# A change to a kernel

A Trainium2 kernel in raw Bass. Each change is traced through the code before it is run; then its result is given, and at the end why.

## The inputs

From the reference program:

~~~python
D_MODEL = 1024
BATCH = 1
SEQ = 256
DEPTH = 1
DEC_BATCH = 1
DEC_SEQ = 1024
PAST_LEN = 128
D_MIX = D_MODEL
POOL_WIDTH = D_MIX // 2
POOL_WINDOWS = (2, 4, 8, 16)
POOL_GROUP = POOL_WIDTH // len(POOL_WINDOWS)
MLSTM_WIDTH = D_MIX - POOL_WIDTH
MLSTM_HEADS = 4
MLSTM_HEAD_DIM = MLSTM_WIDTH // MLSTM_HEADS
CHUNK = 128
N_GATE_COLS = 4 * MLSTM_HEADS
OFF_POOL = 0
OFF_Q = OFF_POOL + POOL_WIDTH
OFF_K = OFF_Q + MLSTM_WIDTH
OFF_V = OFF_K + MLSTM_WIDTH
OFF_O = OFF_V + MLSTM_WIDTH
OFF_G = OFF_O + MLSTM_WIDTH
P_IN = OFF_G + N_GATE_COLS
N_GROUPS = 4
EXPERTS_PER_GROUP = 8
N_EXPERTS = N_GROUPS * EXPERTS_PER_GROUP
TOP_K_INNER = 2
D_EXPERT = D_MODEL // 2
MOE_BLOCK = 128
EPS = 1e-6
kernel_name = "hymba_pool_mlstm_hmoe_encoder"
_drawn_inputs = setup_inputs
def setup_inputs(seed: int = 0) -> dict:
    key = jax.random.key(seed)
    ks = jax.random.split(key, 20)
    f32 = jnp.float32
    nrm = lambda k, shape, s: jax.random.normal(k, shape, f32) * s
    H = MLSTM_HEADS
    i_bias = nrm(ks[6], (DEPTH, 2 * H), 0.1)
    f_bias = jnp.tile(jnp.linspace(3.0, 6.0, H, dtype=f32), 2)[None, :] + nrm(ks[7], (DEPTH, 2 * H), 0.1)
    return {
        "x_prompt": nrm(ks[0], (BATCH, SEQ, D_MODEL), 1.0),
        "x_sample": nrm(ks[1], (DEC_BATCH, DEC_SEQ, D_MODEL), 1.0),
        "norm1_g": 1.0 + nrm(ks[2], (DEPTH, D_MODEL), 0.05),
        "w_in": nrm(ks[3], (DEPTH, D_MODEL, P_IN), D_MODEL ** -0.5),
        "pool_w": nrm(ks[4], (DEPTH, len(POOL_WINDOWS), POOL_GROUP, POOL_GROUP), POOL_GROUP ** -0.5),
        "pool_scale": 1.0 + nrm(ks[5], (DEPTH, POOL_WIDTH), 0.1),
        "gate_b": jnp.concatenate([i_bias, f_bias], axis=-1),
        "head_norm_g": 1.0 + nrm(ks[8], (DEPTH, MLSTM_WIDTH), 0.05),
        "w_out": nrm(ks[9], (DEPTH, D_MIX, D_MODEL), D_MIX ** -0.5),
        "norm2_g": 1.0 + nrm(ks[10], (DEPTH, D_MODEL), 0.05),
        "router_group_w": nrm(ks[11], (DEPTH, D_MODEL, N_GROUPS), D_MODEL ** -0.5),
        "router_group_b": nrm(ks[12], (DEPTH, N_GROUPS), 0.01),
        "router_expert_w": nrm(ks[13], (DEPTH, D_MODEL, N_GROUPS, EXPERTS_PER_GROUP), D_MODEL ** -0.5),
        "router_expert_b": nrm(ks[14], (DEPTH, N_GROUPS, EXPERTS_PER_GROUP), 0.01),
        "expert_w_gate": nrm(ks[15], (DEPTH, N_EXPERTS, D_MODEL, D_EXPERT), D_MODEL ** -0.5),
        "expert_w_up": nrm(ks[16], (DEPTH, N_EXPERTS, D_MODEL, D_EXPERT), D_MODEL ** -0.5),
        "expert_w_down": nrm(ks[17], (DEPTH, N_EXPERTS, D_EXPERT, D_MODEL), D_EXPERT ** -0.5),
        "final_norm_g": 1.0 + nrm(ks[18], (D_MODEL,), 0.05),
    }
def setup_inputs(seed=0):
    import zlib
    import numpy as np
    out = dict(_drawn_inputs(seed))
    spreads = {}
    factors = {'router_group_b': 3.399, 'router_expert_b': 3.554}
    for name, (base, spread) in spreads.items():
        noise = np.random.default_rng([zlib.crc32(name.encode()), seed]).standard_normal(out[name].shape)
        drawn = base * np.exp(spread * noise) if base else spread * noise
        out[name] = __import__('jax').numpy.asarray(drawn.astype(out[name].dtype))
    for name, factor in factors.items():
        out[name] = (out[name] * factor).astype(out[name].dtype)
    return out
~~~

## The kernel

This version passes the check below. Parts that the changes do not touch are left out, as marked.

~~~python
from contextlib import ExitStack
import numpy as np
import concourse.bass as bass
from concourse import mybir
F32 = mybir.dt.float32
F32R = mybir.dt.float32r
BF16 = mybir.dt.bfloat16
I32 = mybir.dt.int32
ALU = mybir.AluOpType
ACT = mybir.ActivationFunctionType
AX = mybir.AxisListType
P = 128
KB = 1024
EPS = 1e-6
MASKED = -1e30
def build(nc, x_prompt, x_sample, norm1_g, w_in, pool_w, pool_scale, gate_b, head_norm_g, w_out,
# ... lines 17 to 20 left out
    T = S0 + S1
    NT = T // P
    C0 = S0 // P
    KD = D // P
    NG = pool_w.shape[1]
    WINDOWS = (2, 4, 8, 16)
    H = head_norm_g.shape[1] // P
# ... lines 28 to 30 left out
    E = GR * EPG
    F = expert_w_gate.shape[3]
    KF = F // P
    NL = GR + E
    CAP = T
    SEGS = [(0, 512), (512, 512), (1024, 256)]
    assert (NT, KD, NG, H, KF, E) == (10, 8, 4, 4, 4, 32) and D == 1024
    xn2_dram = nc.dram_tensor("xn2_scratch", (T, D), F32).ap()
    y_dram = nc.dram_tensor("expert_rows", (2 * T + P, D), F32).ap()
# ... lines 40 to 45 stand in the diff
    top = [base]
    def at(name, off, shape, dt):
        return nc.alloc_sbuf_tensor_at(name, shape, dt, offset=off)
    def const(name, shape, dt=F32):
        size = int(np.prod(shape[1:])) * (2 if dt == BF16 else 4)
        off = top[0]
# ... lines 52 to 59 stand in the diff
    edge = const("edge", [P, NG, 16])
    wpool = const("wpool", [P, NG, P])
# ... lines 62 to 72 left out
    cols = const("cols", [P, NT, 3, 8])
    decay = const("decay", [P, 8, NT])
# ... lines 75 to 83 stand in the diff
    mlast = const("mlast", [64, NT])
    rgs = const("rgs", [P, NT, GR])
# ... lines 86 to 90 left out
    X0 = R0
    xT_hi = at("xT_hi", X0, [P, KD, T], F32R)
    xT_lo = at("xT_lo", X0 + 40 * KB, [P, KD, T], F32R)
    W0 = X0 + 80 * KB
# ... lines 95 to 97 left out
    Q0 = W0 + 40 * KB
    qT = at("qT", Q0, [P, H, T], F32)
    kT = at("kT", Q0 + 20 * KB, [P, H, T], F32)
# ... lines 101 to 111 left out
    g_i, g_f, g_e, g_b, g_m = (at(n, A0 + 5 * KB * i, [64, T], F32)
                               for i, n in enumerate(("g_i", "g_f", "g_e", "g_b", "g_m")))
    V0 = Q0 + 40 * KB + 4 * NT * H * (P + 1)
    ev = at("ev", V0, [P, 4, 512], F32)
    END = V0 + 8 * KB
    assert END <= nc.sbuf_usable_end, (END, nc.sbuf_usable_end, R0)
# ... lines 118 to 130 stand in the diff
        c_off[0] += (int(np.prod(shape[1:])) * 4 + 31) // 32 * 32
        return at(name, off, shape, dt)
# ... lines 133 to 144 left out
        off = m_off[0]
# ... lines 146 to 165 left out
    f_y = at("f_y", X0 + 4 * KB, [P, NT, 2, D], F32)
    f_sq = at("f_sq", X0 + (4 + 8 * NT) * KB, [P, D], F32)
    psum = nc.alloc_psum_tensor("psum", [P, 8, 512], F32)
# ... lines 169 to 171 left out
    with ctx:
        ctx.enter_context(nc.allow_non_contiguous_dma(reason="one word to a partition"))
        def sem(name):
            return ctx.enter_context(nc.semaphore(name))
# ... lines 176 to 178 left out
        ev_out = [sem(f"ev_out{i}") for i in range(4)]
        small_done, first_load = sem("small_done"), sem("first_load")
        pool_step, consts_done, bias_zero, edges_done, gate_slot_zero = (
            sem(n) for n in ("pool_step", "consts_done", "bias_zero", "edges_done", "gate_slot_zero"))
        sq_done, root_done, xn_done, xt_ready, xhi_done, xlo_done = (
            sem(n) for n in ("sq_done", "root_done", "xn_done", "xt_ready", "xhi_done", "xlo_done"))
# ... lines 185 to 195 stand in the diff
        g2_in = sem("g2_in")
        xc_in = [sem(f"xc_in{i}") for i in range(2)]
        hsum_done, hss_done, hroot_done, hrecip_done, hn_done, hT_ready, mixf_done, mixhi_done, mixlo_done = (
            sem(n) for n in ("hsum_done", "hss_done", "hroot_done", "hrecip_done", "hn_done", "hT_ready", "mixf_done",
                             "mixhi_done", "mixlo_done"))
        out_ready, x1_done, x1root_done, xn2_done, xn2T_ready, xn2T_done, logits_ready, logits_taken = (
            sem(n) for n in ("out_ready", "x1_done", "x1root_done", "xn2_done", "xn2T_ready", "xn2T_done", "logits_ready",
# ... lines 203 to 211 stand in the diff
        ehi_done, elo_done, piece_used, rows_ready_m, gx_zero, ext_ready, exhi_done, exlo_done = (
            sem(n) for n in ("ehi_done", "elo_done", "piece_used", "rows_ready_m", "gx_zero",
                             "ext_ready", "exhi_done", "exlo_done"))
        sg_done, h_ready, ht_ready, hthi_done, htlo_done, y_left, y_right, row_picked, row_placed = (
# ... lines 216 to 222 stand in the diff
        block = ctx.enter_context(nc.Block())
        U, G, U_LAST, O, K, Q, VV = 0, NG - 1, NG, NG + 1, NG + 1 + H, NG + 1 + 2 * H, NG + 1 + 3 * H
        NSL = VV + H
# ... lines 226 to 232 stand in the diff
        proj += [("g", G, s) for s in range(NS)]
        proj += [("u", U + c, s) for s in range(1, NS) for c in range(NG - 1)]
        for first, count, kind in ((U_LAST, 1, "u"), (O, H, "o"), (K, H, "k"), (Q, H, "q")):
# ... lines 236 to 239 left out
        NPROJ = len(proj)
# ... lines 241 to 244 left out
        def act_results(n):
            return sum(kind in "ukq" for kind, _, _ in proj[:n])
# ... lines 247 to 258 left out
        ring = []
        for n, (kind, m, s) in enumerate(proj):
# ... lines 261 to 265 left out
        def chunk_of(step, back):
            if not back:
                return step
            return C0 - 1 - step if step < C0 else NT - 1 - (step - C0)
        NU = 4 * NT
        def unit(n):
            step, pair, d = n // 4, n // 2 % 2, n % 2
            return step, pair, d, chunk_of(step, d)
        def complete_after(t):
# ... lines 275 to 280 stand in the diff
            if not isinstance(value, int) or value >= 1:
                eng.wait_ge(s, value)
# ... lines 283 to 298 left out
        def _(sp):
# ... lines 300 to 328 left out
            for d in range(2):
                for kind in range(2):
                    c = kind * 2 * H + d * H
                    sp.dma_start(gbias[32 * d:32 * d + H, kind:kind + 1],
# ... lines 333 to 347 stand in the diff
                if i >= 2:
                    sp.wait_ge(mixlo_done, i - 1)
                sp.dma_start(mixf[:, i % 2, 0:NG, :], pooled_dram[:, t * P:(t + 1) * P]
                             .rearrange("(g p) n -> p g n", p=P)).then_inc(c_in[i % 2], 16)
# ... lines 352 to 394 left out
            last = 2 * n_half - 1
            for c in range(4):
                down_in(last_piece(last, c), last, c)
            for b in range(2):
                sp.wait_ge(y_out[b], 16 * n_half)
# ... lines 400 to 406 stand in the diff
            sp.wait_ge(f_out, 16 * NT)
        @block.gpsimd
        def _(pool):
# ... lines 410 to 418 left out
            pool.affine_select(out=ident[:, :], in_=ident[:, :], compare_op=ALU.not_equal, fill=1.0, base=0,
                               pattern=[[-1, P]], channel_multiplier=1).then_inc(consts_done, 1)
            for t in range(3, NT):
                x_in_tile(t)
                if t == 5:
                    pool.wait_ge(wlo_done, G - 1)
# ... lines 425 to 439 stand in the diff
                for j in range(w // 2):
                    pool.memset(edge[:, g, j:j + 1], w / (j + w // 2)).then_inc(edges_done, 1)
                for j in range(w // 2 - 1):
                    pool.memset(edge[:, g, 15 - j:16 - j], w / (j + 1 + w // 2)).then_inc(edges_done, 1)
            pool.iota(rowval[:, :, :], pattern=[[T, 2], [P, NT]], base=0, channel_multiplier=1).then_inc(consts_done, 1)
            pool.iota(sentinel[:, :], pattern=[[0, E * CAP // 80 // P], [1, P]], base=2 * T,
# ... lines 446 to 452 stand in the diff
            for i, (kind, c, s) in enumerate(ring):
                a, n = SEGS[s]
                dram = ogate_dram if kind == "o" else pooled_dram
# ... lines 456 to 461 stand in the diff
            def entries_out(i):
                pool.wait_ge(slots_done, i + 1)
# ... lines 464 to 515 left out
        def _(pe):
            def product3(out, a, b, start, stop):
                (a_hi, a_lo), (b_hi, b_lo) = a, b
# ... lines 519 to 526 stand in the diff
                pe.wait_ge(xn_done, t + 1)
# ... lines 528 to 553 left out
            for n, (kind, m, s) in enumerate(proj):
# ... lines 555 to 566 left out
                if kind == "o" and n + 1 < NPROJ and proj[n + 1][0] == "k":
                    pe.wait_ge(ev_full, place["a", NG - 1, 2] + 1)
                    pe.wait_ge(rows_ready, 1)
                    for c in range(NT):
                        for kind, row in enumerate((g_m, g_i, g_b)):
                            o = (c % 3) * 108 + kind * 36
                            last = pe.transpose(psum[:, 4 + c // 3, o:o + 36], row[0:36, c * P:(c + 1) * P],
                                                ident[0:36, 0:36])
                    last.then_inc(turned, 1)
                    for r in range(2 * H):
# ... lines 577 to 584 stand in the diff
                for k in range(KD):
                    tok = slice(t * P, (t + 1) * P)
# ... lines 587 to 636 stand in the diff
                if i >= 1:
                    pe.wait_ge(mixf_done, i)
                for k in range(H):
                    last = pe.transpose(psum[:, 4, k * P:(k + 1) * P], h_fb[:, 0, order[i], k * P:(k + 1) * P],
# ... lines 641 to 754 left out
        def _(act):
            steps = [0]
            def link(ins):
                steps[0] += 1
                ins.then_inc(act_step, 1)
                act.wait_ge(act_step, steps[0])
# ... lines 761 to 765 left out
            def x_part(t):
                act.wait_ge(xt_ready, t + 1)
                b = 4 + 2 * (t % 2)
                for half in range(2):
                    ins = act.activation(xT_hi[:, 4 * half:4 * half + 4, t * P:(t + 1) * P],
                                         psum[:, b + half, :].rearrange("p (k n) -> p k n", k=4), ACT.Copy)
                ins.then_inc(xhi_done, 1)
# ... lines 773 to 778 stand in the diff
                src = psum[:, n % 4, 0:length]
                if kind != "g":
                    act.wait_ge(proj_ready, n + 1)
# ... lines 782 to 788 left out
                elif kind == "o":
                    i = place["o", m - O, s]
                    ring_slot(i)
                    act.activation(ev[:, i % 4, 0:length], src, ACT.Sigmoid).then_inc(ev_full, 1)
# ... lines 793 to 802 stand in the diff
                for m2 in parts_after.get(n, ()):
# ... lines 804 to 834 left out
                    w_part(t - 3)
# ... lines 836 to 863 stand in the diff
                for h in range(H):
                    ins = act.activation(h_fb[:, 1, t, h * P:(h + 1) * P], h_fb[:, 0, t, h * P:(h + 1) * P],
# ... lines 866 to 868 left out
            for n in range(NU):
                step, pair, d, ck = unit(n)
# ... lines 871 to 892 stand in the diff
                    act.activation(wo_hi[:, i, :], w_st[:, i % 2, :, :].rearrange("p k n -> p (k n)"),
                                   ACT.Copy).then_inc(wohi_done, 1)
# ... lines 895 to 1019 left out
        def _(dve):
            steps = [0]
            def link(ins):
                steps[0] += 1
                ins.then_inc(dve_step, 1)
                dve.wait_ge(dve_step, steps[0])
# ... lines 1026 to 1079 left out
            def by_direction(fn):
                fn(slice(0, 32), slice(0, T), slice(0, T))
                ins = None
                for a, b in ((0, S0), (S0, T)):
                    rev = slice(b - 1, a - 1 if a else None, -1)
                    ins = fn(slice(32, 64), slice(a, b), rev)
                return ins
# ... lines 1087 to 1115 left out
            def gate_rows_stabilised():
# ... lines 1117 to 1125 left out
                m_end = ends(g_m)
                for a, b in ((0, C0), (C0, NT)):
# ... lines 1128 to 1140 stand in the diff
                link(dve.tensor_tensor(chunked(g_f), chunked(g_e), per_chunk(mlast), ALU.subtract))
                link(turn(g_m, g_e))
# ... lines 1143 to 1145 left out
                dve.tensor_tensor(mlast[:, :], mprev[:, :], mlast[:, :], ALU.subtract).then_inc(rows_ready, 1)
            for n, (kind, m, s) in enumerate(proj):
                if kind == "g":
# ... lines 1149 to 1158 stand in the diff
                    dve.wait_ge(gates_took, 3)
                    dve.scalar_tensor_tensor(out=g_e[:, :], in0=g_f[:, :], scalar=-1.0, in1=g_f[:, :],
                                             op0=ALU.mult, op1=ALU.min).then_inc(g_abs, 1)
                    gate_rows()
                if n + 1 == last_use[NG - 2]:
                    gate_rows_stabilised()
                if n + 1 == last_use[U_LAST]:
# ... lines 1166 to 1217 stand in the diff
                    dve.tensor_tensor(wo_lo[:, i, :], w_st[:, i % 2, :, :].rearrange("p k n -> p (k n)"),
                                      wo_hi[:, i, :].bitcast(F32), ALU.subtract).then_inc(wolo_done, 1)
# ... lines 1220 to 1399 left out
            for c in range(4):
                lo_part(last_piece(last_i, c))
                if c == 0:
# ... lines 1403 to 1409 stand in the diff
                                         in1=x1[:, t, :], op0=ALU.mult, op1=ALU.add).then_inc(f_sum, 1)
# ... lines 1411 to 1441 left out
~~~

## The check

Each version is built for the chip and then run in the instruction-level simulator with its race detector on. The run must end, and the outputs must be finite and agree with the reference within bounds. A version can fail by a data race, a semaphore race, a deadlock, NaN or inf, wrong values, a read of memory that it has not written, or a refusal by the build. The simulator fills memory that was never written with NaN and refuses most reads of bytes that still belong to an earlier tile.

## Change 1, to the kernel above

~~~diff
--- before.py
+++ after.py
@@ -40,6 +40,9 @@
     list_dram = nc.dram_tensor("row_lists", (CAP * E, 1), I32).ap()
     pooled_dram = nc.dram_tensor("pooledT", (PW, T), F32).ap()
     ogate_dram = nc.dram_tensor("ogateT", (MW, T), F32).ap()
+    negm_dram = nc.dram_tensor("neg_max_rows", (2 * H, T), F32).ap()
+    inter_dram = nc.dram_tensor("inter_rows", (2 * H, T), F32).ap()
+    units_dram = nc.dram_tensor("mlstm_units", (2 * NT, P, 2, 6 * P), F32).ap()
     def tokens(t, a, b):
         return (a[0, t * P:(t + 1) * P, :] if t < C0 else b[0, (t - C0) * P:(t - C0 + 1) * P, :])
     base = (nc.sbuf_base + 63) // 64 * 64
@@ -52,8 +55,6 @@
         top[0] += (size + 31) // 32 * 32
         return at(name, off, shape, dt)
     ident = const("ident", [P, P])
-    identb = const("identb", [P, P], BF16)
-    maskb = const("maskb", [P, 2, P], BF16)
     laterb = const("laterb", [P, P], BF16)
     onesb = const("onesb", [P, P], BF16)
     zero_row = const("zero_row", [64, P])
@@ -75,9 +76,9 @@
     stat = const("stat", [P, 4, NT])
     hstat = const("hstat", [P, 2, NT, H])
     slot_i = const("slot_i", [P, NT, 2], I32)
-    row_picks = const("row_picks", [P, 8], F32R)
-    e_inter = const("e_inter", [P, T], F32R)
-    negm = const("negm", [P, T], F32R)
+    inter_rows = const("inter_rows", [P, T])
+    negm_rows = const("negm_rows", [P, T])
+    top_rows = top[0] - 8 * T
     rt = at("rt", top[0] - 4 * T, [P, 512], F32)
     sentinel = at("sentinel", top[0] - 4 * T, [80, E * CAP // 80], I32)
     mprev = const("mprev", [64, NT])
@@ -118,13 +119,14 @@
     h_fb = at("h_fb", X0, [P, 2, NT, MW], F32)
     wo_hi = at("wo_hi", X0 + 40 * KB, [P, KD, D], F32R)
     state = at("state", X0 + 72 * KB, [P, 2, H, P + 1], F32)
-    dn = at("dn", X0 + 77 * KB, [P, 2, 2], F32)
-    rdn = at("rdn", X0 + 77 * KB + 64, [P, 2, 2], F32)
+    dn = at("dn", X0 + 77 * KB, [P, 4, 2], F32)
+    rdn = at("rdn", X0 + 77 * KB + 64, [P, 4, 2], F32)
     wo_lo = at("wo_lo", W0, [P, KD, D], F32R)
-    uk = at("uk", V0, [P, 2, 2, P], F32)
-    wgt = at("wgt", V0 + 2 * KB, [P, 2, 2, P], F32)
-    sT = at("sT", V0 + 4 * KB, [P, 2, 2, P], F32)
-    qi = at("qi", X0 + 77 * KB + 128, [P, 2, 2, P], F32)
+    blk = [at(f"blk{i}", off, [P, 2, 3, 2, P], F32) for i, off in enumerate((V0, top_rows, W0 + 32 * KB))]
+    first_units = at("first_units", X0 + 40 * KB, [P, KD, T], F32)
+    units = at("units", Q0, [P, 8, 6, P], F32)
+    def unit_part(n, kind, hh_):
+        return (first_units[:, 2 * kind + hh_, n * P:(n + 1) * P] if n < 4 else units[:, n % 8, 2 * kind + hh_, :])
     c_off = [Q0]
     def cbuf(name, shape, dt=F32):
         off = c_off[0]
@@ -185,11 +187,17 @@
         pads_zero, whi_done, wlo_done, proj_ready, act_took, gates_took, v_took = (
             sem(n) for n in ("pads_zero", "whi_done", "wlo_done", "proj_ready", "act_took", "gates_took", "v_took"))
         pooled, mixer_ready, ev_full = sem("pooled"), sem("mixer_ready"), sem("ev_full")
-        g_abs, g_exp, g_ln, rows_ready, turned, dec_ready, cols_done, v_ones, state_zero, e_inter_exp, e_inter_hi, e_inter_done = (
+        g_abs, g_exp, g_ln, rows_ready, turned, dec_ready, cols_done, v_ones, inter_done, rows_out = (
             sem(n) for n in ("g_abs", "g_exp", "g_ln", "rows_ready", "turned", "dec_ready", "cols_done", "v_ones",
-                             "state_zero", "e_inter_exp", "e_inter_hi", "e_inter_done"))
-        kq_ready, nm_ready, uk_done, wgt_done, s_done, qi_done, kv_ready, rdn_done, state_done, h_done = (
-            sem(n) for n in ("kq_ready", "nm_ready", "uk_done", "wgt_done", "s_done", "qi_done", "kv_ready", "rdn_done", "state_done", "h_done"))
+                             "inter_done", "rows_out"))
+        nm_in = [sem(f"nm_in{i}") for i in range(3)]
+        inter_in = [sem(f"inter_in{i}") for i in range(3)]
+        blk_out = [sem(f"blk_out{i}") for i in range(3)]
+        masked, kq_ready, wgt_done, ukf_done, s_done = (
+            sem(n) for n in ("masked", "kq_ready", "wgt_done", "ukf_done", "s_done"))
+        tile_in = [sem(f"tile_in{i}") for i in range(NT)]
+        unit_in = tile_in[0:8]
+        kv_ready, rdn_done, state_done, h_done = (sem(n) for n in ("kv_ready", "rdn_done", "state_done", "h_done"))
         wo_load = [sem(f"wo_load{i}") for i in range(2)]
         wohi_done, wolo_done = sem("wohi_done"), sem("wolo_done")
         c_in = [sem(f"c_in{i}") for i in range(2)]
@@ -203,9 +211,8 @@
                              "logits_taken"))
         xn2_out = [sem(f"xn2_out{i}") for i in range(2)]
         list_out = [sem(f"list_out{i}") for i in range(2)]
-        chosen_done, rank_ready, slots_done, count_ready, rounds_done, wexp_done, wts_done = (
-            sem(n) for n in ("chosen_done", "rank_ready", "slots_done", "count_ready", "rounds_done", "wexp_done",
-                             "wts_done"))
+        chosen_done, rank_ready, slots_done, count_ready, rounds_done, wexp_done = (
+            sem(n) for n in ("chosen_done", "rank_ready", "slots_done", "count_ready", "rounds_done", "wexp_done"))
         e_load = [sem(f"e_load{i}") for i in range(NST)]
         first_rows, later_rows = sem("first_rows"), sem("later_rows")
         gx_load = [sem(f"gx_load{i}") for i in range(2)]
@@ -216,7 +223,6 @@
             sem(n) for n in ("sg_done", "h_ready", "ht_ready", "hthi_done", "htlo_done", "y_left", "y_right",
                              "row_picked", "row_placed"))
         y_out = [sem(f"y_out{i}") for i in range(2)]
-        f_in = [sem(f"f_in{i}") for i in range(NT)]
         f_out, gf_in, f_sum, f_root, f_done = sem("f_out"), sem("gf_in"), sem("f_sum"), sem("f_root"), sem("f_done")
         pool_past = sem("pool_past")
         dve_step, act_step = sem("dve_step"), sem("act_step")
@@ -226,7 +232,7 @@
         COL = {U: 0, U_LAST: (NG - 1) * P, Q: PW, K: PW + MW, VV: PW + 2 * MW, O: PW + 3 * MW}
         GATES = PW + 4 * MW
         N_EDGE = sum(w - 1 for w in WINDOWS)
-        N_CONST = 10
+        N_CONST = 7
         proj, mixer_after = [], {}
         NS = len(SEGS)
         proj += [("u", U + c, 0) for c in range(NG - 1)]
@@ -275,6 +281,11 @@
             return 4 * (C0 if t < C0 else max(t, NT - 1 + C0 - t) + 1)
         order = sorted(range(NT), key=complete_after)
         EARLY = NT - 4
+        BLOCKS = [(c, pair) for c in sorted(range(NT), key=lambda c: min(s for s in range(NT) for b in range(2)
+                                                                          if chunk_of(s, b) == c)) for pair in range(2)]
+        NB = len(BLOCKS)
+        def from_zero(step):
+            return step in (0, C0)
         def carries(step):
             return step not in (C0 - 1, NT - 1)
         def wait(eng, s, value):
@@ -333,15 +344,70 @@
                                  gate_b[0:1, c:c + H].rearrange("a h -> h a")).then_inc(consts_in, 16)
             for m in range(2, NSL):
                 slice_in(m)
-            for i in range(KD):
-                if i < 2:
+                if m == K + 1:
+                    sp.wait_ge(rows_ready, 1)
+                    for d in range(2):
+                        sp.dma_start(negm_dram[d * H:(d + 1) * H, :],
+                                     negm_rows[32 * d:32 * d + H, :]).then_inc(rows_out, 16)
+                if m == Q + 2:
+                    sp.wait_ge(inter_done, 1)
+                    for d in range(2):
+                        sp.dma_start(inter_dram[d * H:(d + 1) * H, :],
+                                     inter_rows[32 * d:32 * d + H, :]).then_inc(rows_out, 16)
+            def block_in(i):
+                ck, pair = BLOCKS[i]
+                tok = slice(ck * P, (ck + 1) * P)
+                if i == 0:
+                    sp.wait_ge(rows_out, 64)
+                    for j in range(4):
+                        sp.wait_ge(ev_out[j], 16 * len(ring[j::4]))
+                elif i == 2:
                     sp.wait_ge(wlo_done, NSL)
-                else:
+                elif i >= 3:
+                    sp.wait_ge(blk_out[i % 3], 16 * (i // 3))
+                for kind, rows, arrived in ((0, negm_dram, nm_in), (2, inter_dram, inter_in)):
+                    for d in range(2):
+                        sp.dma_start(blk[i % 3][:, d, kind, :, :],
+                                     rows[d * H + 2 * pair:d * H + 2 * pair + 2, tok].unsqueeze(0)
+                                     .broadcast_to([P, 2, P])).then_inc(arrived[i % 3], 16)
+            def block_out(i):
+                sp.wait_ge(ukf_done, i + 1)
+                sp.wait_ge(s_done, i + 1)
+                sp.dma_start(units_dram[i].rearrange("p d n -> p (d n)"),
+                             blk[i % 3][:, :, :, :, :].rearrange("p d k h n -> p (d k h n)")).then_inc(blk_out[i % 3], 16)
+            def unit_load(n):
+                step, pair, d, ck = unit(n)
+                if n >= 12:
+                    sp.wait_ge(kv_ready, n - 7)
+                dst = first_units[:, 0:6, n * P:(n + 1) * P] if n < 4 else units[:, n % 8, :, :]
+                sp.dma_start(dst, units_dram[BLOCKS.index((ck, pair)), :, d, :]
+                             .rearrange("p (k n) -> p k n", n=P)).then_inc(unit_in[n % 8], 16)
+            def wo_in(i):
+                if i >= 2:
                     sp.wait_ge(wolo_done, i - 1)
                 sp.dma_start(w_st[:, i % 2, :, :].rearrange("p k n -> p (k n)"),
                              w_out[0, i * P:(i + 1) * P, :]).then_inc(wo_load[i % 2], 16)
-            for i in range(4):
-                sp.wait_ge(ev_out[i], 16 * len(ring[i::4]))
+            for i in range(3):
+                block_in(i)
+            for i in range(NB):
+                block_out(i)
+                if i + 3 < NB:
+                    block_in(i + 3)
+                if i == NB // 2:
+                    sp.wait_ge(proj_ready, NPROJ + 4)
+                    for n in range(4):
+                        unit_load(n)
+            for j in range(3):
+                sp.wait_ge(blk_out[j], 16 * len(range(j, NB, 3)))
+            for n in range(4, 12):
+                unit_load(n)
+                if n == 4:
+                    wo_in(0)
+                    wo_in(1)
+            for n in range(12, NU):
+                unit_load(n)
+                if n % 4 == 0 and 2 <= n // 4 - 1 < KD:
+                    wo_in(n // 4 - 1)
             sp.wait_ge(h_done, NU)
             sp.wait_ge(state_done, NU)
             for i, t in enumerate(order):
@@ -400,7 +466,7 @@
             sp.dma_start(gf_b[:, :], final_norm_g.rearrange("(a d) -> a d", a=1).broadcast_to([P, D])).then_inc(gf_in, 16)
             for t in range(NT):
                 for k in range(2):
-                    sp.dma_start(f_y[:, t, k, :], y_dram[k * T + t * P:k * T + (t + 1) * P, :]).then_inc(f_in[t], 16)
+                    sp.dma_start(f_y[:, t, k, :], y_dram[k * T + t * P:k * T + (t + 1) * P, :]).then_inc(tile_in[t], 16)
             for t in range(NT):
                 sp.wait_ge(f_done, t + 1)
                 sp.dma_start(tokens(t, y_prompt, y_sample), x1[:, t, :]).then_inc(f_out, 16)
@@ -425,15 +491,9 @@
                     pool.memset(w_st[:, G % 2, :, :], 0.0).then_inc(gate_slot_zero, 1)
             pool.memset(zero_row[:, :], 0.0).then_inc(consts_done, 1)
             pool.memset(onesb[:, :], 1.0).then_inc(consts_done, 1)
-            for tile, value in ((identb[:, :], 0.0), (maskb[:, :, :], 0.0), (laterb[:, :], 1.0),
-                                (edge[:, :, :], 1.0)):
+            for tile, value in ((laterb[:, :], 1.0), (edge[:, :, :], 1.0)):
                 pool.memset(tile, value).then_inc(pool_step, 1)
-            pool.wait_ge(pool_step, 5)
-            pool.affine_select(out=identb[:, :], in_=identb[:, :], compare_op=ALU.not_equal, fill=1.0, base=0,
-                               pattern=[[-1, P]], channel_multiplier=1).then_inc(consts_done, 1)
-            for d, sign in enumerate((1, -1)):
-                pool.affine_select(out=maskb[:, d, :], in_=maskb[:, d, :], compare_op=ALU.is_ge, fill=MASKED, base=0,
-                                   pattern=[[sign, P]], channel_multiplier=-sign).then_inc(consts_done, 1)
+            pool.wait_ge(pool_step, 3)
             pool.affine_select(out=laterb[:, :], in_=laterb[:, :], compare_op=ALU.is_ge, fill=0.0, base=-1,
                                pattern=[[1, P]], channel_multiplier=-1).then_inc(consts_done, 1)
             for g, w in enumerate(WINDOWS):
@@ -446,7 +506,7 @@
                       channel_multiplier=0).then_inc(pool_step, 1)
             pool.iota(ramp_i[:, 0:EPG], pattern=[[-1, EPG]], base=EPG, channel_multiplier=0).then_inc(pool_step, 1)
             pool.iota(ramp_i[:, EPG:EPG + E], pattern=[[1, E]], base=0, channel_multiplier=0).then_inc(pool_step, 1)
-            pool.wait_ge(pool_step, 8)
+            pool.wait_ge(pool_step, 6)
             pool.tensor_copy(ramp[:, :], ramp_i[:, 0:EPG]).then_inc(consts_done, 1)
             pool.tensor_copy(ebase[:, :], ramp_i[:, EPG:EPG + E]).then_inc(consts_done, 1)
             pool.dma_start(list_dram.rearrange("(q n) a -> q (n a)", q=80), sentinel[:, :]).then_inc(list_set, 16)
@@ -456,6 +516,13 @@
                 pool.wait_ge(ev_full, i + 1)
                 pool.dma_start(dram[c * P:(c + 1) * P, a:a + n], ev[:, i % 4, 0:n]).then_inc(ev_out[i % 4], 16)
             pool.wait_ge(list_set, 16)
+            for i in range(NB):
+                pool.wait_ge(nm_in[i % 3], 32 * (i // 3 + 1))
+                for d, sign in enumerate((1, -1)):
+                    logw = blk[i % 3][:, d, 0, :, :]
+                    ins = pool.affine_select(out=logw, in_=logw, compare_op=ALU.is_ge, fill=MASKED, base=0,
+                                             pattern=[[0, 2], [sign, P]], channel_multiplier=-sign)
+                ins.then_inc(masked, 1)
             for t in order:
                 pool.wait_ge(h_done, complete_after(t))
                 pool.tensor_tensor(h_fb[:, 0, t, :], h_fb[:, 0, t, :], h_fb[:, 1, t, :], ALU.add).then_inc(hsum_done, 1)
@@ -519,8 +586,6 @@
                 pe.matmul(out, a_hi, b_hi, start=start, stop=False)
                 pe.matmul(out, a_hi, b_lo, start=False, stop=False)
                 return pe.matmul(out, a_lo, b_hi, start=False, stop=stop)
-            def picks(r):
-                return row_picks[:, r:r + 1].broadcast_to([P, P])
             def one_row(row):
                 return ident[0:64, row:row + 1].broadcast_to([64, P])
             def x_transposes(t):
@@ -577,8 +642,25 @@
                         last = pe.matmul(psum[:, 7, 256 + r * NT:256 + (r + 1) * NT], one_row(32 * (r // H) + r % H), mlast[:, :],
                                          start=True, stop=True)
                     last.then_inc(dec_ready, 1)
+            def block_scores(i):
+                ck, pair = BLOCKS[i]
+                tok = slice(ck * P, (ck + 1) * P)
+                if i == 0:
+                    pe.wait_ge(cols_done, 1)
+                    pe.wait_ge(act_took, act_results(NPROJ))
+                if i >= 4:
+                    pe.wait_ge(ukf_done, i - 3)
+                    pe.wait_ge(s_done, i - 3)
+                for hh_ in range(2):
+                    pe.transpose(psum[:, 4 + i % 4, hh_ * P:(hh_ + 1) * P], kT[:, 2 * pair + hh_, tok], ident[:, :])
+                for hh_ in range(2):
+                    last = pe.matmul(psum[:, 4 + i % 4, (2 + hh_) * P:(3 + hh_) * P], kT[:, 2 * pair + hh_, tok],
+                                     qT[:, 2 * pair + hh_, tok], start=True, stop=True)
+                last.then_inc(kq_ready, 1)
             for t in range(NT):
                 n = NPROJ + t
+                for i in range(max(2 * t - 1, 0), 2 * t + 1 + (t == NT - 1)):
+                    block_scores(i)
                 if t == 0:
                     pe.wait_ge(wlo_done, NSL)
                 bank_free(pe, n)
@@ -587,50 +669,28 @@
                     last = product3(psum[:, n % 4, :], (xT_hi[:, k, tok], xT_lo[:, k, tok]),
                                     (w_hi[:, :, k, :], w_lo[:, :, k, :]), k == 0, k == KD - 1)
                 last.then_inc(proj_ready, 1)
-            def unit_scores(n):
-                step, pair, d, ck = unit(n)
-                tok = slice(ck * P, (ck + 1) * P)
-                heads = (2 * pair, 2 * pair + 1)
-                if n >= 2:
-                    pe.wait_ge(qi_done, n - 1)
-                for hh_, h in enumerate(heads):
-                    pe.transpose(psum[:, 4 * d, hh_ * P:(hh_ + 1) * P], kT[:, h, tok], ident[:, :])
-                for hh_, h in enumerate(heads):
-                    last = pe.matmul(psum[:, 4 * d, (2 + hh_) * P:(3 + hh_) * P], kT[:, h, tok], qT[:, h, tok],
-                                     start=True, stop=True)
-                last.then_inc(kq_ready, 1)
-                for hh_, h in enumerate(heads):
-                    out = psum[:, 4 * d + 1, hh_ * P:(hh_ + 1) * P]
-                    pe.matmul(out, identb[:, :], maskb[:, d, :], start=True, stop=False)
-                    pe.matmul(out, picks(d * H + h), negm[:, tok], start=False, stop=True)
-                for hh_, h in enumerate(heads):
-                    last = pe.matmul(psum[:, 4 * d + 1, (2 + hh_) * P:(3 + hh_) * P],
-                                     picks(d * H + h), e_inter[:, tok], start=True, stop=True)
-                last.then_inc(nm_ready, 1)
             def unit_rows(n):
                 step, pair, d, ck = unit(n)
-                heads = (2 * pair, 2 * pair + 1)
-                pe.wait_ge(qi_done, n + 1)
-                if n >= 2:
-                    pe.wait_ge(h_done, n - 1)
-                    pe.wait_ge(state_done, n - 1)
-                for hh_, h in enumerate(heads):
-                    out = psum[:, 4 * d + 2, hh_ * (P + 1):(hh_ + 1) * (P + 1)]
-                    pe.matmul(out, qi[:, d, hh_, :], state[:, d, h, :], start=True, stop=False)
-                    last = pe.matmul(out, sT[:, d, hh_, :], v[:, ck, h, :], start=False, stop=True)
+                pe.wait_ge(unit_in[n % 8], 16 * (n // 8 + 1))
+                if n >= 4:
+                    pe.wait_ge(h_done, n - 3)
+                    pe.wait_ge(state_done, n - 3)
+                for hh_ in range(2):
+                    h = 2 * pair + hh_
+                    out = psum[:, n % 4, hh_ * (P + 1):(hh_ + 1) * (P + 1)]
+                    if not from_zero(step):
+                        pe.matmul(out, unit_part(n, 2, hh_), state[:, d, h, :], start=True, stop=False)
+                    last = pe.matmul(out, unit_part(n, 0, hh_), v[:, ck, h, :], start=from_zero(step), stop=True)
                 if carries(step):
-                    for hh_, h in enumerate(heads):
-                        last = pe.matmul(psum[:, 4 * d + 3, hh_ * (P + 1):(hh_ + 1) * (P + 1)], uk[:, d, hh_, :],
-                                         v[:, ck, h, :], start=True, stop=True)
+                    for hh_ in range(2):
+                        last = pe.matmul(psum[:, 4 + n % 4, hh_ * (P + 1):(hh_ + 1) * (P + 1)], unit_part(n, 1, hh_),
+                                         v[:, ck, 2 * pair + hh_, :], start=True, stop=True)
                 last.then_inc(kv_ready, 1)
             pe.wait_ge(v_took, NT)
             pe.wait_ge(v_ones, 1)
-            pe.wait_ge(state_zero, 1)
-            pe.wait_ge(cols_done, 1)
-            unit_scores(0)
+            pe.wait_ge(ukf_done, NB)
+            pe.wait_ge(s_done, NB)
             for n in range(NU):
-                if n + 1 < NU:
-                    unit_scores(n + 1)
                 unit_rows(n)
             def h_transposes(i):
                 pe.wait_ge(hn_done, i + 1)
@@ -773,6 +833,17 @@
             def ring_slot(i):
                 if i >= 4:
                     act.wait_ge(ev_out[i % 4], 16 * (i // 4))
+            def gate_columns():
+                for b in range(4):
+                    cs = min(3, NT - 3 * b)
+                    for kind in range(3):
+                        for d in range(2):
+                            src = psum[:, 4 + b, 0:cs * 108].rearrange("p (c r) -> p c r", c=cs)
+                            o = kind * 36 + 32 * d
+                            act.activation(cols[:, 3 * b:3 * b + cs, kind, d * H:(d + 1) * H], src[:, :, o:o + H],
+                                           ACT.Exp if kind else ACT.Copy)
+                act.activation(decay[:, :, :], psum[:, 7, 256:256 + 2 * H * NT].rearrange("p (r c) -> p r c", r=2 * H),
+                               ACT.Exp).then_inc(cols_done, 1)
             def take(n):
                 kind, m, s = proj[n]
                 a, length = SEGS[s]
@@ -793,10 +864,8 @@
                 elif kind == "k":
                     if m == K and s == 0:
                         act.wait_ge(dec_ready, 1)
-                        act.activation(g_e[:, :], g_e[:, :], ACT.Exp).then_inc(e_inter_exp, 1)
-                        act.wait_ge(e_inter_exp, 1)
-                        act.activation(e_inter[0:64, :], g_e[:, :], ACT.Copy).then_inc(e_inter_hi, 1)
-                        act.wait_ge(e_inter_done, 1)
+                        act.activation(inter_rows[0:64, :], g_e[:, :], ACT.Exp).then_inc(inter_done, 1)
+                        gate_columns()
                     act.activation(kT[:, m - K, a:a + length], src, ACT.Copy, scale=float(P) ** -0.5).then_inc(act_took, 1)
                 elif kind == "q":
                     act.activation(qT[:, m - Q, a:a + length], src, ACT.Copy).then_inc(act_took, 1)
@@ -836,28 +905,42 @@
             x_part(NT - 1)
             for n in range(2, NPROJ):
                 take(n)
-            act.wait_ge(turned, 1)
-            act.wait_ge(dec_ready, 1)
-            for b in range(4):
-                cs = min(3, NT - 3 * b)
-                for kind in range(3):
-                    for d in range(2):
-                        src = psum[:, 4 + b, 0:cs * 108].rearrange("p (c r) -> p c r", c=cs)
-                        o = kind * 36 + 32 * d
-                        act.activation(cols[:, 3 * b:3 * b + cs, kind, d * H:(d + 1) * H], src[:, :, o:o + H],
-                                       ACT.Exp if kind else ACT.Copy)
-            act.activation(decay[:, :, :], psum[:, 7, 256:256 + 2 * H * NT].rearrange("p (r c) -> p r c", r=2 * H),
-                           ACT.Exp).then_inc(cols_done, 1)
-            for t in range(NT):
+            def v_part(t):
                 act.wait_ge(proj_ready, NPROJ + t + 1)
                 src = psum[:, (NPROJ + t) % 4, :].rearrange("p (h n) -> p h n", h=H)
                 if t == 0:
                     act.wait_ge(v_ones, 1)
                 act.activation(v[:, t, 0:H - 1, 0:P], src[:, 1:H, :], ACT.Copy)
                 act.activation(v[:, t, H - 1, 0:P], src[:, 0, :], ACT.Copy).then_inc(v_took, 1)
-            for i in range(4):
-                act.wait_ge(ev_out[i], 16 * len(ring[i::4]))
-            act.wait_ge(cols_done, 1)
+            def block_weights(i):
+                ck, pair = BLOCKS[i]
+                act.wait_ge(kq_ready, i + 1)
+                if i >= 3:
+                    act.wait_ge(blk_out[i % 3], 16 * (i // 3))
+                if i == 1:
+                    act.wait_ge(rows_out, 64)
+                elif i == 2:
+                    act.wait_ge(wlo_done, NSL)
+                elif i == 0:
+                    for j in range(4):
+                        act.wait_ge(ev_out[j], 16 * len(ring[j::4]))
+                for hh_ in range(2):
+                    r = 2 * pair + hh_
+                    ins = act.activation(blk[i % 3][:, 0, 1, hh_, :], psum[:, 4 + i % 4, hh_ * P:(hh_ + 1) * P], ACT.Copy,
+                                         scale=cols[:, ck, 2, r:r + 1])
+                ins.then_inc(ukf_done, 1)
+                act.wait_ge(masked, i + 1)
+                for d in range(2):
+                    for hh_ in range(2):
+                        r = d * H + 2 * pair + hh_
+                        wgt = blk[i % 3][:, d, 0, hh_, :]
+                        ins = act.activation(wgt, wgt, ACT.Exp, bias=cols[:, ck, 0, r:r + 1])
+                ins.then_inc(wgt_done, 1)
+            block_weights(0)
+            for t in range(NT):
+                for i in range(2 * t + 1, min(2 * t + 3, NB)):
+                    block_weights(i)
+                v_part(t)
             def head_squares(i):
                 t = order[i]
                 act.wait_ge(hsum_done, i + 1)
@@ -871,22 +954,13 @@
                 while squared < NT and complete_after(order[squared]) + 5 <= n:
                     head_squares(squared)
                     squared += 1
-                act.wait_ge(kq_ready, n + 1)
-                if n >= 2:
-                    act.wait_ge(kv_ready, n - 1)
+                act.wait_ge(rdn_done, n + 1)
                 for hh_ in range(2):
-                    r = d * H + 2 * pair + hh_
-                    ins = act.activation(uk[:, d, hh_, :], psum[:, 4 * d, hh_ * P:(hh_ + 1) * P], ACT.Copy,
-                                         scale=cols[:, ck, 2, r:r + 1])
-                ins.then_inc(uk_done, 1)
-                act.wait_ge(nm_ready, n + 1)
-                if n >= 2:
-                    act.wait_ge(s_done, n - 1)
-                for hh_ in range(2):
-                    r = d * H + 2 * pair + hh_
-                    ins = act.activation(wgt[:, d, hh_, :], psum[:, 4 * d + 1, hh_ * P:(hh_ + 1) * P], ACT.Exp,
-                                         bias=cols[:, ck, 0, r:r + 1])
-                ins.then_inc(wgt_done, 1)
+                    h = 2 * pair + hh_
+                    ins = act.activation(h_fb[:, d, ck, h * P:(h + 1) * P],
+                                         psum[:, n % 4, hh_ * (P + 1):hh_ * (P + 1) + P], ACT.Copy,
+                                         scale=rdn[:, n % 4, hh_:hh_ + 1])
+                ins.then_inc(h_done, 1)
                 if n % 4 == 3 and step < KD:
                     i = step
                     act.wait_ge(wo_load[i % 2], 16 * (i // 2 + 1))
@@ -1128,13 +1202,7 @@
                     dve.tensor_tensor(mprev[:, a + 1:b], m_end[:, a:b - 1], b_end[:, a:b - 1], ALU.add)
                 link(dve.tensor_copy(mlast[:, :], m_end))
                 dve.wait_ge(list_set, 16)
-                link(by_direction(lambda r, o, i: dve.tensor_scalar(negm[r, o], g_m[r, i], -1.0, None, ALU.mult)))
-                by_direction(lambda r, o, i: dve.scalar_tensor_tensor(
-                    out=negm[64 + r.start:64 + r.stop, o], in0=g_m[r, i], scalar=-1.0, in1=negm[r, o].bitcast(F32),
-                    op0=ALU.mult, op1=ALU.subtract))
-                for d in range(2):
-                    dve.tensor_tensor(row_picks[:, d * H:(d + 1) * H], ident[:, 32 * d:32 * d + H],
-                                      ident[:, 64 + 32 * d:64 + 32 * d + H], ALU.add)
+                by_direction(lambda r, o, i: dve.tensor_scalar(negm_rows[r, o], g_m[r, i], -1.0, None, ALU.mult))
                 dve.tensor_tensor(chunked(g_i), per_chunk(mprev), chunked(g_m), ALU.subtract)
                 link(dve.scalar_tensor_tensor(out=g_b[:, :], in0=g_f[:, :], scalar=-1.0, in1=g_m[:, :],
                                               op0=ALU.mult, op1=ALU.subtract))
@@ -1149,10 +1217,6 @@
                     if s == 0:
                         dve.wait_ge(xlo_done, NT)
                     gates_in(s, n)
-                if kind == "k" and m == K and s == 0:
-                    dve.wait_ge(e_inter_hi, 1)
-                    dve.tensor_tensor(e_inter[64:P, :], g_e[:, :], e_inter[0:64, :].bitcast(F32),
-                                      ALU.subtract).then_inc(e_inter_done, 1)
                 for m2 in parts_after.get(n, ()):
                     w_part(m2)
                 if kind == "g" and s == NS - 1:
@@ -1166,52 +1230,57 @@
                     dve.wait_ge(edges_done, N_EDGE)
                     for g in range(NG):
                         pool_group(g)
-            dve.wait_ge(e_inter_done, 1)
+            dve.wait_ge(cols_done, 1)
             dve.memset(v[:, :, :, P:P + 1], 1.0).then_inc(v_ones, 1)
+            def block_products(i):
+                ck, pair = BLOCKS[i]
+                tok = slice(ck * P, (ck + 1) * P)
+                keys = psum[:, 4 + i % 4, 0:2 * P].rearrange("p (h n) -> p h n", h=2)
+                scores = psum[:, 4 + i % 4, 2 * P:4 * P].rearrange("p (h n) -> p h n", h=2)
+                dve.wait_ge(inter_in[i % 3], 32 * (i // 3 + 1))
+                dve.wait_ge(kq_ready, i + 1)
+                qi = blk[i % 3][:, :, 2, :, :]
+                for d in range(2):
+                    dve.tensor_tensor(qi[:, d, :, :], qi[:, d, :, :], qT[:, 2 * pair:2 * pair + 2, tok], ALU.mult)
+                dve.tensor_tensor(blk[i % 3][:, 1, 1, :, :], keys,
+                                  cols[:, ck, 2, H + 2 * pair:H + 2 * pair + 2].unsqueeze(2).broadcast_to([P, 2, P]),
+                                  ALU.mult)
+                dve.wait_ge(wgt_done, i + 1)
+                for d in range(2):
+                    ins = dve.tensor_tensor(blk[i % 3][:, d, 0, :, :], scores, blk[i % 3][:, d, 0, :, :], ALU.mult)
+                ins.then_inc(s_done, 1)
+            for i in range(NB):
+                block_products(i)
             dve.wait_ge(proj_ready, NPROJ + NT)
-            dve.memset(state[:, :, :, :], 0.0).then_inc(state_zero, 1)
-            def pair_of(x):
-                return x[:, 0:2 * (P + 1)].rearrange("p (h n) -> p h n", h=2)
-            def weighted(n):
-                step, pair, d, ck = unit(n)
-                tok = slice(ck * P, (ck + 1) * P)
-                dve.wait_ge(wgt_done, n + 1)
-                if n >= 2:
-                    dve.wait_ge(kv_ready, n - 1)
-                dve.tensor_tensor(sT[:, d, :, :], psum[:, 4 * d, 2 * P:4 * P].rearrange("p (h n) -> p h n", h=2),
-                                  wgt[:, d, :, :], ALU.mult).then_inc(s_done, 1)
-                dve.tensor_tensor(qi[:, d, :, :], qT[:, 2 * pair:2 * pair + 2, tok],
-                                  psum[:, 4 * d + 1, 2 * P:4 * P].rearrange("p (h n) -> p h n", h=2),
-                                  ALU.mult).then_inc(qi_done, 1)
             def heads_out(n):
                 step, pair, d, ck = unit(n)
                 r = d * H + 2 * pair
                 dve.wait_ge(kv_ready, n + 1)
-                num = pair_of(psum[:, 4 * d + 2, :])
-                wait(dve, h_done, n - 1)
-                link(dve.tensor_tensor(dn[:, d, :], num[:, :, P], cols[:, ck, 1, r:r + 2], ALU.max))
-                link(dve.scalar_tensor_tensor(out=dn[:, d, :], in0=num[:, :, P], scalar=-1.0,
-                                              in1=dn[:, d, :], op0=ALU.mult, op1=ALU.max))
-                dve.reciprocal(rdn[:, d, :], dn[:, d, :]).then_inc(rdn_done, 1)
-                if carries(step):
-                    for hh_ in range(2):
-                        ins = dve.scalar_tensor_tensor(
-                            out=state[:, d, 2 * pair + hh_, :], in0=state[:, d, 2 * pair + hh_, :],
-                            scalar=decay[:, r + hh_, step:step + 1],
-                            in1=psum[:, 4 * d + 3, hh_ * (P + 1):(hh_ + 1) * (P + 1)], op0=ALU.mult, op1=ALU.add)
+                num = psum[:, n % 4, 0:2 * (P + 1)].rearrange("p (h n) -> p h n", h=2)
+                gained = psum[:, 4 + n % 4, 0:2 * (P + 1)].rearrange("p (h n) -> p h n", h=2)
+                def keep(hh_):
+                    old = state[:, d, 2 * pair + hh_, :]
+                    return dve.scalar_tensor_tensor(out=old, in0=old, scalar=decay[:, r + hh_, step:step + 1],
+                                                    in1=gained[:, hh_, :], op0=ALU.mult, op1=ALU.add)
+                wait(dve, h_done, n - 3)
+                steps[0] += 2
+                dve.tensor_tensor(dn[:, n % 4, :], num[:, :, P], cols[:, ck, 1, r:r + 2], ALU.max).then_inc(dve_step, 1)
+                if not carries(step):
+                    dve.sem_inc(state_done, 1)
+                elif from_zero(step):
+                    dve.tensor_copy(state[:, d, 2 * pair:2 * pair + 2, :], gained).then_inc(state_done, 1)
                 else:
-                    ins = dve.memset(state[:, d, 2 * pair:2 * pair + 2, :], 0.0)
-                ins.then_inc(state_done, 1)
-                dve.wait_ge(rdn_done, n + 1)
-                dve.tensor_tensor(h_fb[:, d, ck, 2 * pair * P:(2 * pair + 2) * P].rearrange("p (h n) -> p h n", h=2),
-                                  num[:, :, 0:P], rdn[:, d, :].unsqueeze(2).broadcast_to([P, 2, P]),
-                                  ALU.mult).then_inc(h_done, 1)
-            dve.wait_ge(cols_done, 1)
+                    keep(0)
+                dve.wait_ge(dve_step, steps[0] - 1)
+                dve.scalar_tensor_tensor(out=dn[:, n % 4, :], in0=num[:, :, P], scalar=-1.0, in1=dn[:, n % 4, :],
+                                         op0=ALU.mult, op1=ALU.max).then_inc(dve_step, 1)
+                if carries(step) and not from_zero(step):
+                    keep(1).then_inc(state_done, 1)
+                dve.wait_ge(dve_step, steps[0])
+                dve.reciprocal(rdn[:, n % 4, :], dn[:, n % 4, :]).then_inc(rdn_done, 1)
             for n in range(NU + 1):
                 if n < NU:
-                    weighted(n)
-                if n >= 1:
-                    heads_out(n - 1)
+                    heads_out(n)
                 if n % 4 == 0 and 1 <= n // 4 <= KD:
                     i = n // 4 - 1
                     dve.wait_ge(wohi_done, i + 1)
@@ -1403,7 +1472,7 @@
                     y_half(last_i - 1, 0, down_piece(last_i, 3)[0] + 1)
             y_half(last_i, 1, last_piece(last_i, 3)[0] + 1)
             def final_sum(t):
-                dve.wait_ge(f_in[t], 32)
+                dve.wait_ge(tile_in[t], 32 + 16 * len(range(t, NU, 8)) * (t < 8))
                 link(dve.scalar_tensor_tensor(out=x1[:, t, :], in0=f_y[:, t, 0, :], scalar=wts[:, 0, t:t + 1],
                                               in1=x1[:, t, :], op0=ALU.mult, op1=ALU.add))
                 dve.scalar_tensor_tensor(out=x1[:, t, :], in0=f_y[:, t, 1, :], scalar=wts[:, 1, t:t + 1],
~~~

### Trace

1. The diff in order.
   - DRAM: `negm_dram`, `inter_dram`, `units_dram` added.
   - SBUF: `identb`, `maskb`, `row_picks` removed. `inter_rows` and `negm_rows` replace the F32R pair. `blk[0..2]`, `first_units` and `units` are aliases, and `dn`/`rdn` get 4 slots.
   - Semaphores: `nm_in`, `inter_in`, `blk_out` (3 each), `tile_in` (10, with `unit_in` its first 8), `masked`, `ukf_done`, `rows_out`, `inter_done`; `f_in` removed.
   - SP: row stores, block loads and stores, unit loads, `wo_in`. Pool: fewer constants, in-place masks. PE: `block_scores` (banks 4 to 7), `unit_rows` (banks n%4 and 4+n%4).
   - ACT: `gate_columns`, `block_weights`, h output. DVE: `block_products`, new `heads_out`. The final sum waits on `tile_in`.

2. Constant counts. Setup memsets fall from 4 to 2, so the waits 5 and 8 become 3 and 6. Three selects that incremented `consts_done` are gone, and `N_CONST` goes from 10 to 7. These agree.

3. Is `negm_rows` free when written? `sentinel` lies on it, and `dve.wait_ge(list_set, 16)` stays ahead of the write. SP reads after `rows_ready`, incremented by a later DVE instruction past several `link` waits. Rows 0:4 and 32:36 are both written.

4. Do the waits inside SP's slice loop deadlock? K=9, Q=13, NSL=21. The `rows_ready` wait follows `slice_in(10)`, and its producer needs only slices up to 7. The `inter_done` wait follows `slice_in(15)`, and its producer needs slices up to 12. With four slots visible in the V product, preparation runs only a few slices ahead. No cycle appears.

5. `gate_columns` waits only on `dec_ready`. PE increments that after `turned`, and the Trainium skill (TensorE) says matmuls complete in program order. `cols_done` then covers the reads of g_e and banks 4 to 7 before they are reused.

6. Block slots. Each is 2·3·2·128·4 = 6144 B. `blk0` lies in `ev` (8 KB), guarded by the `ev_out` waits. `blk1` covers `inter_rows` (5120 B) and 1 KB of `negm_rows`; SP waits `rows_out` 64 = 4·16. `blk2` is at W0+32 KB, guarded by `wlo_done` NSL. At i=3 SP waits `blk_out[0]` ≥ 16. `inter_in[0]` then reaches 64, and DVE waits 32·(3//3+1)=64. At i=19 the value is 16·6=96 for blocks 1, 4, ..., 16. Later loads into a slot follow consumption of the earlier ones.

7. `block_scores` runs 0; 1,2; ...; 17,18,19. Bank 4+i%4 is reused after `ukf_done` and `s_done` i-3. Do ACT and DVE share a bank at once? ACT copies `psum[:, 4 + i % 4, hh_ * P:...]` after `kq_ready`. DVE reads `keys` in the same bank after `inter_in` and `kq_ready`, before `wgt_done`. Nothing orders these two reads. The Trainium skill (PSUM) counts read against read in one bank and quadrant as a collision. The removed code had DVE read that bank only after `wgt_done`. This is a possible bank conflict on silicon; whether the simulator objects to two reads is not shown.

8. Mask: the kept condition is sign·(j-p) ≥ 0, with p the key and j the query, over [2,128]. The operand is SBUF, legal for Pool. -1e30 plus the bias gives exp 0.

9. Unit loads into `first_units`. For n<4 they touch columns 0:512 of six rows of `xT_lo`. `proj_ready` NPROJ+4 means V products of tiles 0 to 3 are finished. The source blocks are 0 to 3. `block_in(11..13)` has already waited for blocks 0 to 10, so DRAM is written.

10. `units` takes 24 KB at Q0, over `qT` and part of `kT`. The waits on all `blk_out` close that reuse. Unit 12 reuses slot 4 after `kv_ready` 5, which follows unit 4's reads. Memory reuse is ordered.

11. Are the unit semaphores as safe as the slots? Unit 0 increments `unit_in[0]` by 16. SP then issues units 4 to 11 with no consumption wait, since `if n >= 12` is the only guard. Unit 8 increments `unit_in[8 % 8]`, the same semaphore. PE waits `unit_in[0] >= 16` for unit 0.

12. Does anything make load 0 complete before load 8 is issued? SP waits on `proj_ready`, `ukf_done`, `s_done` and `blk_out`, none of which follows load 0. PE's wait for unit 0 is not ahead of the issue of load 8 either. The Trainium skill (DMA) says completion is not FIFO per issuing engine, and that two DMAs in flight on one semaphore can satisfy a wait meant for the first. Pairs 1/9, 2/10 and 3/11 repeat this. Pair 4/12 is safe through `kv_ready` 5, as is 8/16 through 9. Long elapsed time makes actual stale data unlikely, yet the order is absent.

13. `heads_out`: for a non-carrying step DVE issues bare `dve.sem_inc(state_done, 1)`. At n=4 the preceding `tensor_copy` lies before an instruction that `dve_step` waits for, so it is done. At n=36 the preceding `keep(1)` of unit 35 comes after the last such instruction. `kv_ready` 37 needs only `state_done` 33. If `sem_inc` is sequencer-run, it can overtake unit 35's increment.

14. State: steps 0 and 2 start from zero by copy and skip the state matmul. Unit n reads what unit n-4 wrote, waiting `state_done` n-3. `dn` slots wait `h_done` n-3. `wo_hi` part 0 is written by ACT at n=3 after `rdn_done` 4, when units 0 to 3 are consumed. `wo_in(2)` waits `wolo_done` 1, reached at DVE's n=4 with units loaded.

15. The final wait for t=0 is 32+16·5=112, matching 40 units over 8 semaphores. For t=8 and 9 it is 32. PE consumed all the unit increments before these.

16. Weighing: arithmetic, layouts and slot reuse hold. Step 12's missing order exists on every schedule as a relation between increments and a wait. Step 7's conflict comes earlier in time but rests on two reads. The forecast is a semaphore race on `unit_in[0..3]`, with a bank conflict as the alternative.

Verdict before the run: it fails with a semaphore race (chance of passing: 32 in 100).

### Result

The version failed with a data race.

~~~text
PsumBankConflict: PSUM bank conflict (core 0): DVE READ(psum) and the earlier Activation READ(psum) both use PSUM bank 4, partitions 0-31, and nothing orders them: the earlier instruction is Activation instruction #156 and engine DVE is only synchronized with Activation instructions through #154.
Prior Instruction I-5508 : ACT Activation out=[dt.float32@blk0_109_set+384:[[1536, 128], [1, 128]]] in=[dt.float32@psum_set+2176:[[4096, 128], [1, 128]], 0, dt.float32@cols_66_set+17:[[240, 128], [1, 1]], 0] func=ActivationFunctionType.Copy  update:S[ukf_done]++1
Current Instruction I-6789 : DVE TensorTensor out=[dt.float32@blk0_109_set+1024:[[1536, 128], [1, 256]]] in=[dt.float32@psum_set+2048:[[4096, 128], [1, 256]], dt.float32@cols_66_set+20:[[240, 128], [1, 2], [0, 128]]] op=AluOpType.mult 
~~~

## Trying a fix

Step 7 found it: ACT I-5508, the `ukf_done` copy, and DVE I-6789, the `keys` product, both read bank 4; DVE is synchronized only through #154, not #156. A `ukf_done` wait before `keys` orders them. Steps 11 to 13's counts are mended too.

~~~diff
--- before.py
+++ after.py
@@ -378,5 +378,5 @@
             def unit_load(n):
                 step, pair, d, ck = unit(n)
-                if n >= 12:
+                if n >= 8:
                     sp.wait_ge(kv_ready, n - 7)
                 dst = first_units[:, 0:6, n * P:(n + 1) * P] if n < 4 else units[:, n % 8, :, :]
@@ -1243,4 +1243,5 @@
                 for d in range(2):
                     dve.tensor_tensor(qi[:, d, :, :], qi[:, d, :, :], qT[:, 2 * pair:2 * pair + 2, tok], ALU.mult)
+                dve.wait_ge(ukf_done, i + 1)
                 dve.tensor_tensor(blk[i % 3][:, 1, 1, :, :], keys,
                                   cols[:, ck, 2, H + 2 * pair:H + 2 * pair + 2].unsqueeze(2).broadcast_to([P, 2, P]),
@@ -1266,14 +1267,14 @@
                 steps[0] += 2
                 dve.tensor_tensor(dn[:, n % 4, :], num[:, :, P], cols[:, ck, 1, r:r + 2], ALU.max).then_inc(dve_step, 1)
-                if not carries(step):
-                    dve.sem_inc(state_done, 1)
-                elif from_zero(step):
+                if from_zero(step):
                     dve.tensor_copy(state[:, d, 2 * pair:2 * pair + 2, :], gained).then_inc(state_done, 1)
-                else:
+                elif carries(step):
                     keep(0)
                 dve.wait_ge(dve_step, steps[0] - 1)
                 dve.scalar_tensor_tensor(out=dn[:, n % 4, :], in0=num[:, :, P], scalar=-1.0, in1=dn[:, n % 4, :],
                                          op0=ALU.mult, op1=ALU.max).then_inc(dve_step, 1)
-                if carries(step) and not from_zero(step):
+                if not carries(step):
+                    dve.sem_inc(state_done, 1)
+                elif not from_zero(step):
                     keep(1).then_inc(state_done, 1)
                 dve.wait_ge(dve_step, steps[0])
~~~

ACT's key copies wait for nothing that DVE produces in the same block, so the new wait closes the conflict without a cycle. Loads 8 to 11 wait for `kv_ready` 1 to 4, which need only loads 0 to 3. The bare increment now follows the `dve_step` wait on the unit's first DVE instruction, which is behind unit 35's `keep(1)`. All counts stay the same. The main risk is a later fault, in a left-out part, that the first one hid. Chance of passing: 77 in 100.

The patched version passed the check.

The run confirms that the patched version passes with the `ukf_done` wait; it was not run on a chip. That wait cures the conflict and gives up overlapped bank reads. The `n >= 8` guard and the moved `sem_inc` were not tested alone; the guard gives up loading units 8 to 11 before units 0 to 3 are consumed. "need only loads 0 to 3" holds among the unit loads alone: `kv_ready` 1 to 4 also need `v_took`, `v_ones`, `ukf_done` and `s_done`, and none of these needs a later unit load.

## Why change 1 failed

The rule is the Trainium skill's (PSUM): two engines must not use one bank and quadrant unordered, reads against reads included. It measured wrong read data and error 1004, so a chip would be harmed too if the reads overlapped. Before the change, ACT's `uk` copies preceded its `wgt_done` increment, for which DVE waited before reading bank `4 * d`.

The trace in hindsight. Step 7 found the exact pair, then discounted it: "whether the simulator objects to two reads is not shown". The check lists races, and the skill page that the step cited includes reads against reads. Step 16 then ranked it below `unit_in`, although block 0 comes far earlier.

Step 12 is likely false in "none of which follows load 0". Loads 0 to 3 are issued at `i == NB // 2`, before the stores of blocks 11 to 19, and SP waits for all `blk_out` before `unit_load(4)`. By the Trainium skill (DMA), a semaphore increment lands after every earlier write of its SDMA engine. With the 128-partition shapes both likely use all 16 engines, so on a chip loads 0 to 3 have likely landed before load 8. The patched version orders load 8 after unit 0's consumption in any case, so its pass does not show that the guard was needed.

Step 13's bare `sem_inc` was moved in the same patch. The message does not concern it and no run tested it alone, so whether it could fail stays open.

To carry over. When work on one PSUM bank and quadrant is split between ACT and DVE, check that a semaphore orders the two engines' accesses, reads included: a shared wait on the PE producer orders neither against the other.
